# A change to a kernel

A Trainium2 kernel in raw Bass. Each change is traced through the code before it is run; then its result is given, and at the end why.

## The inputs

From the reference program:

~~~python
D_MODEL = 1024
BATCH = 1
SEQ = 512
DEPTH = 2
D_FF = 2816
MLSTM_HEADS = 4
MLSTM_HEAD_DIM = 64
MLSTM_WIDTH = MLSTM_HEADS * MLSTM_HEAD_DIM
MLSTM_CHUNK = 64
SSM_HEADS = 8
SSM_HEAD_DIM = 64
SSM_WIDTH = SSM_HEADS * SSM_HEAD_DIM
SSM_STATE = 128
SSM_GROUPS = 2
SSM_CONV = 4
SSM_CONV_DIM = SSM_WIDTH + 2 * SSM_GROUPS * SSM_STATE
SSM_CHUNK = 128
DIFF_HEADS = 4
DIFF_QK_DIM = 32
DIFF_V_DIM = 64
DIFF_WIDTH = DIFF_HEADS * DIFF_V_DIM
Q_BLOCK = 128
REL_BUCKETS = 32
REL_MAX_DIST = 128
D_MIX = MLSTM_WIDTH + SSM_WIDTH + DIFF_WIDTH
IN_SPLIT_SIZES = (MLSTM_WIDTH, MLSTM_WIDTH, MLSTM_WIDTH, MLSTM_WIDTH, MLSTM_HEADS, MLSTM_HEADS,
                  SSM_WIDTH, SSM_CONV_DIM, SSM_HEADS,
                  2 * DIFF_HEADS * DIFF_QK_DIM, 2 * DIFF_HEADS * DIFF_QK_DIM, DIFF_WIDTH)
D_IN = sum(IN_SPLIT_SIZES)
NORM_EPS = 1e-6
DEPTH_2 = 1
GRID_W = 64
CTX_LEN = 256
MIX_WIDTH = D_MODEL
DN_WIDTH = MIX_WIDTH // 2
DN_HEADS = 4
DN_HEAD_DIM = DN_WIDTH // DN_HEADS
def setup_inputs(seed=0):
    out = dict(first_inputs(seed))
    for name, value in second_inputs(seed + 1).items():
        if name != "x":
            out[name + "_2"] = value
    return out
def setup_inputs(seed=0):
    import zlib
    import numpy as np
    out = dict(_drawn_inputs(seed))
    spreads = {}
    factors = {'ssm_conv_b': 5.277,
     'ctx_2': 6.973,
     'c_ctx_2': 8.0,
     'b_mod_2': 8.0,
     'norm1_2': 8.0,
     'norm2_2': 8.0,
     'a_log_2': 3.73,
     'dn_norm_2': 8.0,
     'pool_scale_2': 4.297,
     'norm_f_2': 2.827}
    for name, (base, spread) in spreads.items():
        noise = np.random.default_rng([zlib.crc32(name.encode()), seed]).standard_normal(out[name].shape)
        drawn = base * np.exp(spread * noise) if base else spread * noise
        out[name] = __import__('jax').numpy.asarray(drawn.astype(out[name].dtype))
    for name, factor in factors.items():
        out[name] = (out[name] * factor).astype(out[name].dtype)
    return out
~~~

## The kernel

This version passes the check below. Parts that the changes do not touch are left out, as marked.

~~~python
import math
import numpy as np
import concourse.bass as bass
import concourse.mybir as mybir
from concourse.alu_op_type import AluOpType as ALU
F32 = mybir.dt.float32
FR = mybir.dt.float32r
U32 = mybir.dt.uint32
ACT = mybir.ActivationFunctionType
AX = mybir.AxisListType.X
T = 512
D = 1024
FF = 2816
# ... lines 14 to 19 left out
SLOT = 2048
CONSTS = ["ident", "one", "b32", "GT", "LE", "LT", "GE", "NEGU", "I2"]
def const_arrays():
    p = np.arange(128)[:, None]
    j = np.arange(128)[None, :]
    c = {
        "ident": p == j, "one": np.ones((128, 128)), "b32": (p // 32 == j // 32) / 32.0,
        "GT": p > j, "LE": p <= j, "LT": p < j, "GE": p >= j,
        "NEGU": np.where(p <= j, 0.0, BIG), "I2": p % 64 == j % 64,
    }
    k = np.concatenate([np.asarray(c[n], np.float32) for n in CONSTS], 1)
    sel = np.zeros((4, 4, 128), np.float32)
    for h in range(4):
        sel[h, h] = 1.0
    rel = 511 - np.arange(640)
    n = np.maximum(rel, 0)
    nf = np.maximum(n, 1).astype(np.float32)
    large = 16 + (np.log(nf / np.float32(16)) / np.float32(np.log(8.0)) * np.float32(16)).astype(np.int32)
# ... lines 38 to 44 stand in the diff
            return np.clip(q - w // 2, 0, m), np.clip(q - w // 2 + w, 0, m)
        lr, hr = bounds(8)
        lc, hc = bounds(64)
# ... lines 48 to 57 stand in the diff
ROWS = [(f"{n}{l}", w) for l in range(2) for n, w in
        (("gb_", 64), ("al_", 32), ("D_", 8), ("lam_", 128))] + [
    ("al2", 8), ("dtb2", 8), ("dn", 128)]
def offsets(spec):
    out, at = {}, 0
# ... lines 63 to 66 left out
class Count:
    def __init__(self, nc, name, k):
        self.sem, self.n, self.value, self.k = nc.alloc_semaphore(name), 0, {}, k
    def tick(self, key, by=1):
        self.n += by
        assert self.value.setdefault(key, self.n) == self.n, key
        return self.sem, by
    def at(self, key):
        return self.sem, (self.value.get(key, 1) if self.k.counting else self.value[key])
class Part:
    def __init__(self, count, name):
        self.count, self.name = count, name
    def tick(self, key, by=1):
        return self.count.tick((self.name, key), by)
    def at(self, key):
        return self.count.at((self.name, key))
# ... lines 83 to 85 left out
    def wait_ge(self, *points):
        for sem, v in points:
            if self.seen.get(sem.name, 0) < v:
                self.seen[sem.name] = v
                self.h.wait_ge(sem, v)
# ... lines 91 to 93 left out
class Ring:
    def __init__(self, k, name, slots, before=None):
        self.slots, self.count, self.released = slots, 0, {}
        self.landed = [k.count(f"{name}{i}") for i in range(len(slots))]
        self.before = before or {}
# ... lines 99 to 105 left out
    def free(self, e, n):
        i = self.place(n)
        if n >= len(self.slots):
            for c, key in self.released.get(self.last(n), ()):
                e.wait_ge(c.at(key))
        else:
            for c, key in self.before.get(i, ()):
                e.wait_ge(c.at(key))
    def load(self, e, n, src, w=SLOT):
# ... lines 115 to 117 left out
    def at(self, n):
        return self.landed[self.place(n)].at(n)
    def slot(self, n, w=SLOT):
        return self.slots[self.place(n)][:, 0:w]
class Once(Ring):
# ... lines 123 to 131 left out
    def load(self, e, n, src):
        i, c = self.place(n), 0
        self.free(e, n)
        for part in self.slots[i]:
            w = part.shape[1]
            e.h.dma_start(part, src[:, c:c + w]).then_inc(*self.landed[i].tick(n if c + w == SLOT else (n, c), 16))
            c += w
    def chunk(self, n, c):
        for part in self.slots[self.place(n)]:
# ... lines 141 to 143 left out
def mm(e, out, l, r, start=True, stop=True):
    return e.h.matmul(out, l, r, start=start, stop=stop)
# ... lines 146 to 149 left out
def tt(e, out, a, b, op):
    return e.h.tensor_tensor(out, a, b, op)
def ts(e, out, a, s1, op0, s2=None, op1=None):
    if op1 is None:
        return e.h.tensor_scalar(out, a, s1, None, op0)
    return e.h.tensor_scalar(out, a, s1, s2, op0, op1)
def stt(e, out, a, s, b, op0, op1):
    return e.h.scalar_tensor_tensor(out, a, s, b, op0, op1)
# ... lines 158 to 161 left out
def v3(ap, a):
    return ap.rearrange("p (a b) -> p a b", a=a)
def v4(ap, a, b):
    return ap.rearrange("p (a b c) -> p a b c", a=a, b=b)
# ... lines 166 to 175 left out
class Kernel:
    def __init__(self, nc, A, out_x):
        self.nc, self.A, self.out_x, self.counting = nc, A, out_x, True
# ... lines 179 to 181 left out
        self.bank = [nc.alloc_psum_tensor(f"ps{i}", [128, 512], F32) for i in range(8)]
        al = self.al
        self.ring = Ring(self, "w_landed", [al(SLOT) for _ in range(NSLOT)])
        self.kst = al(128 * len(CONSTS))
        self.K = {n: self.kst[:, i * 128:(i + 1) * 128] for i, n in enumerate(CONSTS)}
        self.CO = {n: i * 128 for i, n in enumerate(CONSTS)}
        self.sel = al(512)
# ... lines 189 to 202 left out
        self.b4f = al(2048)
# ... lines 204 to 216 left out
    def count(self, name):
        if name not in self.counts:
            self.counts[name] = Count(self.nc, name, self)
        return self.counts[name]
    def at(self, a, n, dt=F32):
        h = self.nc.alloc_sbuf_tensor_at(f"b{self.nbuf}", [128, n], dt, offset=MEM_AT + 4 * a)
        self.nbuf += 1
        self.where[h.name] = a
        return h[:, :]
# ... lines 226 to 232 left out
    def reset(self, to=None):
        self.top = self.base if to is None else to
    def fr(self, ap):
        return self.at(self.where[ap.tensor.name] + ap.offset, ap.shape[1], FR)
# ... lines 237 to 239 left out
    def col(self, n, i=0, w=1):
        return self.cols[:, self.coff[n][0] + i:self.coff[n][0] + i + w]
# ... lines 242 to 248 left out
class Stage:
    def __init__(self, k, kind, name):
        self.k, self.name = k, name
        self.P, self.S, self.V, self.G = (Part(k.count(f"{kind}_{n}"), name) for n in ("sums", "acts", "vecs", "pools"))
# ... lines 253 to 256 left out
    def enter(self, e):
        for c, key in self.before.ends:
            e.wait_ge(c.at(key))
    def sp(self, e):
        pass
    def pool(self, e):
        pass
class Item:
    def __init__(self, kind, n, half, src, tag, nf=8):
        self.kind, self.n, self.half, self.src, self.tag, self.nf = kind, n, half, src, tag, nf
class Dense(Stage):
    after, presplit = None, False
    def units(self):
        fr, region = self.k.fr, self.k.units
        self.uhi = [fr(region[:, 2048 * i:2048 * i + 1024]) for i in range(3)]
        self.ulo = [fr(region[:, 2048 * i + 1024:2048 * i + 2048]) for i in range(3)]
    def add(self, kind, src, w, tag, nf=8):
        n = self.k.ring.reserve(1)
        for half in range(2):
# ... lines 276 to 286 left out
    def first(self):
# ... lines 288 to 291 left out
        it = self.items[i]
        if it.half == 0:
            self.k.ring.load(e, it.n, *it.src)
    def views(self, i):
        it, u = self.items[i], (self.g0 + i) % 3
        slot = self.k.ring.slot(it.n, it.src[1])
# ... lines 298 to 306 left out
        it = self.items[i]
        return self.P.at(("sum", i + 1 if it.kind == "tok" and it.half == 0 else i))
    def split_act(self, e, i):
        hi, lo, src = self.views(i)
        e.wait_ge(self.k.ring.at(self.items[i].n))
# ... lines 312 to 317 left out
    def split_lo(self, e, i):
        hi, lo, src = self.views(i)
        e.wait_ge(self.S.at(("hi", i)))
        tt(e, lo, src, hi.bitcast(F32), ALU.subtract).then_inc(*self.lower(i).tick(("lo", i)))
# ... lines 322 to 329 left out
    def fm_pe(self, e, i, bank, n, src, ready, order=range(8)):
        hi, lo, _ = self.views(i)
# ... lines 332 to 337 left out
    def tok_pe(self, e, i, bank, src, ready, tiles=(0, 1)):
        half = self.items[i].half
        w = [self.views(j) for j in (i - half, i - half + 1)]
        for t in [2 * half + j for j in tiles]:
            c = slice(t * 128, t * 128 + 128)
            for k in range(8):
                hi, lo, _ = w[k // 4]
# ... lines 345 to 379 left out
    def norm_dve(self, e, bank, n):
        r = self.k.ms[:, 0:n // 128]
        e.wait_ge(self.P.at("norm"))
        ts(e, r, bank[:, 0:n // 128], 1.0 / D, ALU.mult, EPS, ALU.add).then_inc(*self.V.tick("mean"))
# ... lines 384 to 391 left out
    def scale_act(self, e, bank, n, dst, full=None):
# ... lines 393 to 400 left out
    def scale_dve(self, e, n, src, dst, scale_col, shift_col=None, full=None, behind=()):
        r = self.rstd[:, 0:n]
        e.wait_ge(self.S.at("rstd"))
        for k in range(9):
# ... lines 405 to 414 left out
            if k:
                j = k - 1
                e.wait_ge(self.S.at(("nhi", j)))
                tt(e, dst(j)[1], self.norm_tmp(j, n, full), dst(j)[0].bitcast(F32), ALU.subtract).then_inc(
# ... lines 419 to 447 left out
class Begin(Dense):
    def __init__(self, k):
        super().__init__(k, "begin", "start")
        self.items = []
        self.dma = {n: k.count(f"in_{n}") for n in ("cols", "k_const")}
# ... lines 453 to 458 left out
    def act(self, e):
        k, A, after = self.k, self.k.A, self.after
        e.h.dma_start(k.cols, A["cols"]).then_inc(*self.dma["cols"].tick(0, 16))
# ... lines 462 to 476 left out
        k, after = self.k, self.after
# ... lines 478 to 487 left out
class Modulation(Stage):
# ... lines 489 to 491 left out
        self.oh, self.rb, self.neg = al(640), al(4), al(640)
# ... lines 493 to 495 left out
        self.dma = {n: k.count(f"in_{n}") for n in ("k_oh", "rel_bias", "k_neg", "smallw", "k_sel", "rows", "F_out", "bias", "crow")}
# ... lines 497 to 509 left out
    def sp(self, e, name, i):
        k, A = self.k, self.k.A
# ... lines 512 to 524 left out
        k, B = self.k, self.k.bank
# ... lines 526 to 537 left out
    def act(self, e, name, i):
        k, A = self.k, self.k.A
# ... lines 540 to 589 left out
    def pool(self, e, name, i):
        k = self.k
        if name == "relout":
            e.wait_ge(self.V.at(("F", 1, 3)))
            e.h.dma_start(k.Fd.ap().rearrange("h p x -> p h x"), self.F).then_inc(*self.dma["F_out"].tick(0, 16))
            e.wait_ge(self.dma["F_out"].at(0))
            src = bass.AP(tensor=k.Fd, offset=127, ap=[[639, 128], [128 * 640, 4], [1, 512]])
            e.h.dma_start(k.bias4, src).then_inc(*self.dma["bias"].tick(0, 16))
        elif name == "MOD":
            self.consts(e)
# ... lines 600 to 664 left out
class Delta(Stage):
    SETUP = ("soft", "beta", "decay", "cum", "first")
    NAMES = ("ex", "kk", "tr", "lev0", "lev1", "lev2", "lev3", "lev4", "lev5", "Y", "off", "wu", "wS", "state")
    def __init__(self, k, name, nt, kT, Kt, Vt, qT, ab, O, groups, parts, al, host=None):
        super().__init__(k, "delta", name)
        self.ready, self.after = host is None, None
# ... lines 671 to 675 left out
        part = lambda a: [a[:, 128 * q:128 * q + 128] for q in range(m)]
# ... lines 677 to 685 left out
        self.B = k.bank[8 - m:]
# ... lines 687 to 718 left out
    def pool(self, e, *step):
        return self.pool_step(e, *step) if step else self.run(e, self.pool_step, self.after and self.after.early_pool)
# ... lines 721 to 725 left out
    def tile(self, step, j):
        return step if j < 4 else self.nt - 1 - step
# ... lines 728 to 731 left out
    def cs(self, step, j):
        return slice(self.tile(step, j) * 128, self.tile(step, j) * 128 + 128)
    def half(self, j):
        return (0, 64) if j < 4 else (64, 0)
    def pe_step(self, e, name, r):
        k, P, S, V, G, K = self.k, self.P, self.S, self.V, self.G, self.k.K
        nt, n8 = self.nt, 8 * self.nt
        s, J = self.rounds[r]
        R = (slice(0, 64), slice(64, 128))
# ... lines 741 to 841 left out
    def pair_pe(self, e, lev, s, pair):
        P, S, V = self.P, self.S, self.V
        R = (slice(0, 64), slice(64, 128))
        (L, M), (B, C) = ([x[j % self.m] for j in pair] for x in (self.LB, self.B))
# ... lines 846 to 862 left out
        k, P, S, V = self.k, self.P, self.S, self.V
# ... lines 864 to 922 left out
    def weights(self, e, r, j, part):
        K, s = self.k.K, self.rounds[r][0]
# ... lines 925 to 928 left out
    def dve_step(self, e, name, r):
        k, P, S, V, G, K = self.k, self.P, self.S, self.V, self.G, self.k.K
# ... lines 931 to 966 left out
        for j in J if name not in self.SETUP else ():
# ... lines 968 to 983 left out
            elif name[:3] == "lev" and (q % 2 or name != "lev0"):
                lev, T = int(name[3]), self.LB[q][:, 128:192]
# ... lines 986 to 998 left out
                    e.h.tensor_copy(self.TT[q][0:64, 0:64], B[0:64, 128:192]).then_inc(*V.tick((s, j, "T", 6)))
# ... lines 1000 to 1026 left out
        k, S, G = self.k, self.S, self.G
# ... lines 1028 to 1054 left out
class Context(Conv):
# ... lines 1056 to 1070 left out
        self.dma = k.count("in_ctx")
# ... lines 1072 to 1091 left out
        src, dst = (self.kT, self.Kt) if m < 2 else (self.vT, self.Vt)
# ... lines 1093 to 1095 left out
    def pool(self, e, name, i):
        pass
    def pe(self, e, name, i):
        k, P, S, V, B = self.k, self.P, self.S, self.V, self.k.bank
# ... lines 1100 to 1118 left out
        elif name == "turn":
            e.wait_ge(S.at(("raw", 7)), V.at(("cmean", 0)), V.at(("cfin", 3)))
            src, _ = self.turn(i)
# ... lines 1122 to 1126 left out
        k, P, S, V, B = self.k, self.P, self.S, self.V, self.k.bank
# ... lines 1128 to 1146 left out
        k, P, S, V, B = self.k, self.P, self.S, self.V, self.k.bank
# ... lines 1148 to 1175 left out
class FFN(Dense):
# ... lines 1177 to 1185 left out
        self.items, self.nt = [], 4
# ... lines 1187 to 1227 left out
    def pool(self, e):
        for name, i in self.steps():
            if name == "guest":
                self.guest.pool(e, *i)
            elif name == "nsplit":
                self.after.split_pool(e, i)
        yield
# ... lines 1235 to 1268 left out
    def pe(self, e):
        k, P, S, V = self.k, self.P, self.S, self.V
        for name, i in self.steps():
# ... lines 1272 to 1277 left out
            elif name == "sum":
# ... lines 1279 to 1290 left out
                else:
                    grp = it.tag[1]
                    hi, lo, _ = self.views(i)
# ... lines 1294 to 1301 left out
        k, P, S, V = self.k, self.P, self.S, self.V
# ... lines 1303 to 1336 left out
        k, P, S, V = self.k, self.P, self.S, self.V
# ... lines 1338 to 1380 left out
class Mixer(Dense):
# ... lines 1382 to 1384 left out
    def __init__(self, k, l):
# ... lines 1386 to 1400 left out
        cut = lambda at, n: r[:, at:at + n]
# ... lines 1402 to 1421 left out
        self.items = []
        win = k.A["win"][l]
        for kind, name, first, n in (("fm", "xbc", 2, 4), ("fm", "qk", 0, 2), ("tok", "V1", 8, 1), ("fm", "dqk", 6, 2),
                                     ("tok", "dv", 12, 1), ("tok", "z", 10, 2), ("tok", "mo", 9, 1)):
            for i in range(n):
                self.add(kind, win[first + i], SLOT, (name, i))
        self.np = len(self.items)
        for blk in range(4):
# ... lines 1430 to 1433 left out
    def out_pe(self, e, j, places):
# ... lines 1435 to 1437 left out
        hi, lo, _ = self.views(i)
# ... lines 1439 to 1456 left out
    def raw_pe(self, e, i, blocks):
        hi, lo, _ = self.views(i)
# ... lines 1459 to 1486 left out
    THIRDS = ((0, 4, 10, 16), (0, 5, 11, 16))
# ... lines 1488 to 1595 left out
    def put(self, i):
        kind, blk, half = self.items[i].tag
# ... lines 1598 to 1624 left out
    def pe(self, e):
        k, P, S, V, G, K, B = self.k, self.P, self.S, self.V, self.G, self.k.K, self.k.bank
# ... lines 1627 to 1793 left out
    def third_pe(self, e, i, m):
        half = self.items[i].half
# ... lines 1796 to 1798 left out
        cut = self.THIRDS[half]
        for n in range(cut[m], cut[m + 1]):
            t, c = n // 8, n % 8
            j = i - half + c // 4
            hi, lo, _ = self.views(j)
# ... lines 1804 to 1810 left out
        k, P, S, V, B = self.k, self.P, self.S, self.V, self.k.bank
# ... lines 1812 to 1844 left out
        P, S, V, B = self.P, self.S, self.V, self.k.bank
# ... lines 1846 to 1863 left out
        P, S, V, B = self.P, self.S, self.V, self.k.bank
# ... lines 1865 to 1884 left out
    def act(self, e):
        k, P, S, V, G, B = self.k, self.P, self.S, self.V, self.G, self.k.bank
        self.enter(e)
        for name, i in self.steps():
# ... lines 1889 to 2037 left out
            elif name == "parts":
                e.wait_ge(P.at(("turn", {0: 1, 6: 7}.get(i, i))))
                act(e, self.op(i)[0], B[self.turn_bank(i)][:, :], ACT.Copy, scale=k.col(f"yw_{self.l}", i)).then_inc(
                    *S.tick(("yhi", i)))
            yield
    def tap_act(self, e, n):
# ... lines 2044 to 2048 left out
        act(e, self.cvt[n % 4], self.xbc[:, n, 0:512], ACT.Identity, k.col(f"cb_{self.l}", n), k.cols[:, w:w + 1]).then_inc(
# ... lines 2050 to 2059 left out
    def dve(self, e):
        k, P, S, V, K, B, G = self.k, self.P, self.S, self.V, self.k.K, self.k.bank, self.G
        self.enter(e)
        for name, i in self.steps():
# ... lines 2064 to 2108 left out
            elif name == "mA":
                h = i
                e.wait_ge(P.at(("pv", h - 2)) if h >= 2 else P.at(("ssd", 7)), V.at(("Es", 7, 3)))
                for s in range(4):
# ... lines 2113 to 2118 left out
                    tt(e, self.dg[x], B[7][:, s0:s0 + 128], K["NEGU"], ALU.add).then_inc(*V.tick(("dg", h, s)))
# ... lines 2120 to 2132 left out
            elif name == "dsum":
                e.wait_ge(P.at(("dsum", i)))
                ts(e, self.dcol[:, 16 * i:16 * i + 16], B[6 if i < 3 else 7][:, 0:16], EPS, ALU.add).then_inc(*V.tick(("dmean", i)))
# ... lines 2136 to 2150 left out
            elif name == "sA":
# ... lines 2152 to 2160 left out
                tt(e, v3(self.dg2[x], 4), v3(B[2 + x][:, :], 4), K["NEGU"].unsqueeze(1).to_broadcast([128, 4, 128]),
                   ALU.subtract).then_inc(*V.tick(("dg2", h)))
# ... lines 2163 to 2174 left out
            elif name == "sroot":
                ms = self.sms
                e.wait_ge(S.at(("ssq", 1, 3)))
                ts(e, ms, ms, 1.0 / 256, ALU.mult, EPS, ALU.add).then_inc(*V.tick("smean"))
                e.wait_ge(V.at("smean"))
                e.h.reciprocal(ms, ms).then_inc(*V.tick("srec"))
            elif name == "snorm":
                g = i
                e.wait_ge(S.at("srs"))
                for t in range(4):
                    y, c = self.Yg(t, g), 4 * g + t
                    ts(e, y, y, self.sms[:, c:c + 1], ALU.mult).then_inc(*V.tick(("snorm", t, g)))
            elif name == "parts":
                e.wait_ge(P.at(("turn", i)), S.at(("yhi", i)))
                stt(e, self.op(i)[1], B[self.turn_bank(i)][:, :], k.col(f"yw_{self.l}", i), self.op(i)[0].bitcast(F32), ALU.mult,
                    ALU.subtract).then_inc(*V.tick(("ylo", i)))
            yield
    def rms_dve(self, e, i, Y, ms, which, there):
        V, S, l = self.V, self.S, self.l
# ... lines 2194 to 2198 left out
        if i == 4:
# ... lines 2200 to 2202 left out
            ts(e, ms, ms, 1.0 / 64, ALU.mult, EPS, ALU.add).then_inc(*V.tick((which, "mean")))
# ... lines 2204 to 2215 left out
    def pool(self, e):
        k, V, G, S = self.k, self.V, self.G, self.S
        self.enter(e)
        for name, i in self.steps():
# ... lines 2220 to 2223 left out
            elif name == "gates":
# ... lines 2225 to 2230 left out
                ts(e, self.u1, self.e1, 1.0, ALU.add).then_inc(*G.tick("gu"))
                e.wait_ge(G.at("gu"))
                ts(e, self.d1, self.u1, -1.0, ALU.add).then_inc(*G.tick("gd"))
                e.wait_ge(G.at("gd"))
                tt(e, self.e1, self.e1, self.d1, ALU.subtract).then_inc(*G.tick("ge"))
                ts(e, self.SPx, self.SPx, 0.0, ALU.max).then_inc(*G.tick("relu"))
# ... lines 2237 to 2246 left out
                ts(e, self.X[:, :, 4:12], self.X[:, :, 4:12], -1.0, ALU.mult).then_inc(*G.tick("X"))
            elif name == "cum":
                e.wait_ge(S.at("Bg"))
                tt(e, self.cc, self.G1[:, :, 0:4], self.Bg, ALU.subtract).then_inc(*G.tick("cc"))
# ... lines 2251 to 2272 left out
        k, S, V = self.k, self.S, self.V
# ... lines 2274 to 2281 left out
        S, V = self.S, self.V
# ... lines 2283 to 2285 left out
    def gate_dve(self, e, name):
        k, P, S, V, B = self.k, self.P, self.S, self.V, self.k.bank
# ... lines 2288 to 2293 left out
        elif name == "mt":
# ... lines 2295 to 2302 left out
            tt(e, lam[:, 4:5], lam[:, 2:3], lam[:, 3:4], ALU.subtract).then_inc(*V.tick("lamdiff"))
            e.wait_ge(V.at("lamdiff"))
            ts(e, lam[:, 5:6], lam[:, 4:5], self.lam_init, ALU.add).then_inc(*V.tick("lam"))
class Mixer2(Conv):
    def __init__(self, k):
# ... lines 2308 to 2313 left out
        self.gate, self.ab = v3(al(2048), 4), v3(al(64), 4)
        vTf, tmpf = al(2048), al(2048)
        self.vT = self.O = v3(vTf, 4)
        self.poolT = v3(tmpf, 4)
# ... lines 2318 to 2330 stand in the diff
                          (8, "ut"), (9, "ut")):
            self.add("fm" if kind == "fm" else "tok", w[blk], SLOT, (kind, blk))
        self.number()
        self.last_gate = max(i for i, it in enumerate(self.items) if it.tag[0] == "gate")
        self.nbox = k.ring.reserve(4)
        self.ends = [(self.V, "O"), (self.S, ("mT", 3)), (self.P, ("pool", 3))]
    def sp(self, e):
        for i in range(len(self.items)):
            self.load_sp(e, i)
        for g in range(4):
            self.k.ring.load(e, self.nbox + g, self.k.A["k_box"][g])
        yield
    def steps(self):
        yield from self.first()
        yield "norm", 0
        pend, fin = [], []
        for i, it in enumerate(self.items):
            late = it.kind == "tok" and it.half
# ... lines 2349 to 2371 left out
            if it.tag[0] == "fm":
# ... lines 2373 to 2375 left out
                if self.scale(c) is not None:
# ... lines 2377 to 2385 left out
        for g in range(4):
            yield "box", g
# ... lines 2388 to 2390 left out
    def conv_of(self, i):
        it = self.items[i]
        return 2 * it.tag[1] + it.half
    def tok_to(self, i):
# ... lines 2395 to 2400 stand in the diff
        return [src[:, i, t * 128:t * 128 + 128] for i in range(4)], dst[:, t, :]
    def pe(self, e):
        k, P, S, V, B = self.k, self.P, self.S, self.V, self.k.bank
        self.enter(e)
        for name, i in self.steps():
# ... lines 2406 to 2409 left out
            elif name == "sum" and i > 1:
# ... lines 2411 to 2416 left out
                else:
                    old = [j for j in range(i) if self.items[j].kind == "tok" and self.items[j].half == it.half]
                    if old:
                        e.wait_ge(S.at(("tok", old[-1])))
# ... lines 2421 to 2436 left out
            elif name == "turn":
                if i < 4:
                    e.wait_ge(S.at(("tok", len(self.items) - 1)))
# ... lines 2440 to 2443 left out
                src, _ = self.turn(i)
                for c in range(4):
                    e.wait_ge(self.conv_done(4 + 4 * (i // 4) + c))
                    p = k.tr(e, B[i % 6][:, c * 128:c * 128 + 128], src[c])
# ... lines 2448 to 2463 stand in the diff
                e.wait_ge(S.at(("mT", i)), self.dma.at(0))
                if i >= 2:
                    e.wait_ge(V.at(("pool", i - 2)))
                mm(e, B[b][:, :], self.poolw[:, i * 128:i * 128 + 128], self.mT[:, i, :]).then_inc(*P.tick(("pool", i)))
            yield
    def pair_pe(self, e):
# ... lines 2470 to 2472 left out
        for c in range(8):
            e.wait_ge(self.V.at(("h", c)))
            for i in range(2):
                hi, lo, _ = w[i]
                p = mm3(e, self.k.bank[4 + i][:, :], (hi[:, c, :], lo[:, c, :]), self.hp(c), c == 0, c == 7)
                if c == 7:
                    p.then_inc(*self.P.tick(("sum", i)))
    def act(self, e):
# ... lines 2481 to 2486 stand in the diff
            elif name == "norm":
                self.split_act(e, 2)
                self.norm_act(e, B[7], 512)
# ... lines 2490 to 2494 left out
            elif name == "sum":
# ... lines 2496 to 2499 left out
                else:
                    e.wait_ge(P.at(("sum", i)))
                    half = 0.5 if it.tag[0] == "gate" else 1.0
                    act(e, self.tok_to(i), v3(B[it.half][:, :], 2), ACT.Copy, scale=half).then_inc(*S.tick(("tok", i)))
# ... lines 2504 to 2507 left out
            elif name == "gate":
                e.wait_ge(S.at(("tok", self.last_gate - 1 + i // 2)), P.at("small_tr"))
# ... lines 2510 to 2515 left out
            elif name == "box":
                e.wait_ge(P.at(("box", i)), V.at(("conv", 11, 3)))
                e.h.copy(self.mT[:, i, :], B[2 * (i % 2)][:, :]).then_inc(*S.tick(("mT", i)))
            yield
    def dve(self, e):
        k, P, S, V, B = self.k, self.P, self.S, self.V, self.k.bank
# ... lines 2522 to 2524 left out
        for name, i in self.steps():
            if name == "split":
                self.split_dve(e, i)
            elif name == "norm":
# ... lines 2529 to 2531 left out
                for c in range(9):
# ... lines 2533 to 2537 left out
                    if c:
                        hi, lo = self.hp(c - 1)
                        e.wait_ge(S.at(("nhi", c - 1)))
                        stt(e, lo, k.two[(c - 1) % 2], k.MOD[:, c - 1, 0:1], hi.bitcast(F32), ALU.add, ALU.subtract).then_inc(
# ... lines 2542 to 2561 left out
                e.wait_ge(P.at(("turn", i)))
                e.h.tensor_copy(self.turn(i)[1], B[i % 6][:, :]).then_inc(*V.tick(("turn", i)))
            elif name == "O":
                e.wait_ge(P.at(("turn", 7)))
# ... lines 2566 to 2573 stand in the diff
        super().__init__(k, "outb", "outb")
        self.m, self.nt, self.delta = m, 4, delta
        self.ms = k.oms
        at = k.where[m.O.tensor.name]
# ... lines 2578 to 2581 left out
        self.dma = k.count("in_router")
        tail = k.at(k.where[k.sw.tensor.name], 1024)
        cut = lambda a: [k.fr(a[:, 512 * i:512 * i + 512]) for i in range(a.shape[1] // 512)]
        self.ohi = cut(k.hTf[:, 1024:3072]) + cut(m.qkf[:, 2048:4096])
        self.olo = cut(m.qkf[:, 0:2048]) + cut(k.hTf[:, 0:1024]) + cut(tail)
        self.units()
        self.items = []
        for blk in range(4):
            self.add("fm", k.A["wout2"][0, blk], SLOT, ("out", blk))
# ... lines 2591 to 2622 left out
    def mean_dve(self, e, t):
# ... lines 2624 to 2626 left out
        ts(e, ms, ms, 1.0 / 128, ALU.mult, EPS, ALU.add).then_inc(*self.V.tick(("mean", t)))
# ... lines 2628 to 2639 left out
    def early_act(self, e, name, i):
# ... lines 2641 to 2646 left out
        elif name == "pool":
            e.wait_ge(self.delta.P.at((3, self.delta.rounds[3][1][-1], "kk")))
            e.h.copy(self.op(4 + i)[0], self.m.poolT[:, i, :]).then_inc(*self.S.tick(("yhi", 4 + i)))
# ... lines 2650 to 2654 left out
    def early_pool(self, e, name, i):
# ... lines 2656 to 2662 left out
        elif name == "pool":
            e.wait_ge(self.V.at(("normed", 11)), self.S.at(("yhi", 4 + i)))
            tt(e, self.op(4 + i)[1], self.m.poolT[:, i, :], self.op(4 + i)[0].bitcast(F32), ALU.subtract).then_inc(
                *self.G.tick(("ylo", 4 + i)))
    def part_pe(self, e, i, order, start, stop):
        hi, lo, _ = self.views(i)
# ... lines 2669 to 2676 left out
    def pe(self, e):
        k, P, S, V, B = self.k, self.P, self.S, self.V, self.k.bank
# ... lines 2679 to 2688 left out
        for i in range(8):
# ... lines 2690 to 2692 left out
            if i == 1:
                e.wait_ge(V.at("wsum"))
                mm(e, B[7][:, 0:16], k.K["one"], self.wsum).then_inc(*P.tick("base"))
# ... lines 2696 to 2704 left out
    def act(self, e):
        k, P, S, V, B = self.k, self.P, self.S, self.V, self.k.bank
# ... lines 2707 to 2711 left out
        e.h.dma_start(self.wr, v3(k.A["smallw"][:, 384:512], 8)).then_inc(*self.dma.tick(0, 16))
# ... lines 2713 to 2724 left out
    def dve(self, e):
        k, P, S, V, B = self.k, self.P, self.S, self.V, self.k.bank
# ... lines 2727 to 2730 left out
        for c in range(4):
            e.wait_ge(S.at(("yhi", c)))
            tt(e, self.op(c)[1], B[c][:, :], self.op(c)[0].bitcast(F32), ALU.subtract).then_inc(*V.tick(("ylo", c)))
        for i in range(8):
# ... lines 2735 to 2740 left out
            if i == 0:
                e.wait_ge(self.dma.at(0))
# ... lines 2743 to 2751 left out
class Experts(Dense):
# ... lines 2753 to 2755 left out
        at = k.where[k.units.tensor.name]
# ... lines 2757 to 2778 left out
        self.oh = [k.fr(x) for x in k.two]
        self.xt = [self.xe, later_a[:, 0:1024], later_b[:, 0:1024], later_b[:, 1024:2048]]
        self.rows = [later_a[:, 1024:1536], later_a[:, 1536:2048], k.two[0], self.iot]
        half = lambda a: [a[:, 0:SLOT], a[:, SLOT:2 * SLOT]]
# ... lines 2783 to 2789 left out
        self.dma = {n: k.count(f"d_{n}") for n in ("h",)}
        self.gat = [k.count(f"gather{i}") for i in range(8)]
        self.ring = Once(k, "e_landed", self.slots, (8, 15, 16))
# ... lines 2793 to 2799 left out
        self.ring.before[7] = [(self.before.G, ("gate", 3))]
        self.ring.before[8] = [(self.before.V, ("normed", 15))]
# ... lines 2802 to 2804 left out
        self.ring.before[13] = self.ring.before[14] = self.ring.before[15] = [(self.before.P, ("sum", 7))]
        self.ring.before[16] = [(self.P, ("ht", 7))]
        self.ring.before[17] = self.ring.before[18] = self.ring.before[19] = [(self.gat[0], 0)]
# ... lines 2808 to 2823 left out
    def wide_pe(self, e, pr, m, bank, src, halves=(0, 1)):
        for kh in halves:
            n = 24 * pr + 4 * m + 2 * kh
            e.wait_ge(self.ring.at(n), self.ring.at(n + 1))
# ... lines 2828 to 2845 left out
    def y_pe(self, e, pr):
        P, V = self.P, self.V
        for c in range(8):
            e.wait_ge(V.at(("ye", pr, 1)), V.at(("oh", pr)))
# ... lines 2850 to 2855 left out
            mm(e, b[:, :], self.ylo[:, f], self.oh[pr % 2], False, True).then_inc(*P.tick(("y", pr, c)))
# ... lines 2857 to 2875 left out
        S, V = self.S, self.V
# ... lines 2877 to 2889 left out
        k, P, S, V, B = self.k, self.P, self.S, self.V, self.k.bank
# ... lines 2891 to 2902 left out
        for src, rev, b, name in ((self.vals, self.rev[:, 64:128], 0, "vT"), (self.idxf, self.rev[:, 0:64], 2, "ixT")):
# ... lines 2904 to 2957 left out
    def act(self, e):
        k, P, S, V, B = self.k, self.P, self.S, self.V, self.k.bank
# ... lines 2960 to 2970 left out
        for pr in range(8):
            x = pr % 2
            for h in range(2):
# ... lines 2974 to 2977 left out
                if pr == 7 and h == 0:
                    e.wait_ge(V.at(("oh", 7)))
# ... lines 2980 to 3022 left out
    def final_mean(self, e, g):
        V = self.V
# ... lines 3025 to 3028 left out
        ts(e, m, m, 1.0 / D, ALU.mult, EPS, ALU.add).then_inc(*V.tick(("mean", g)))
        e.wait_ge(V.at(("mean", g)))
        e.h.reciprocal(m, m).then_inc(*V.tick(("recip", g)))
    def final_dve(self, e):
        P, S, V, B = self.P, self.S, self.V, self.k.bank
        for h in range(2):
# ... lines 3035 to 3042 left out
            tt(e, self.ylo[:, cs], t, self.yhi[:, cs].bitcast(F32), ALU.subtract).then_inc(*V.tick(("ylo", h)))
# ... lines 3044 to 3060 left out
    def xT_dve(self, e, pr):
        P, V = self.P, self.V
        if pr >= 2:
            e.wait_ge(P.at(("y", pr - 2, 7)))
        ts(e, self.oh[pr % 2], self.iot, self.ixf[:, pr:pr + 1], ALU.is_equal).then_inc(*V.tick(("oh", pr)))
# ... lines 3066 to 3076 left out
    def dve(self, e):
        k, P, S, V, B, lg, mx = self.k, self.P, self.S, self.V, self.k.bank, self.lg, self.mx
# ... lines 3079 to 3081 left out
        ts(e, r, B[7][:, 0:4], 1.0 / D, ALU.mult, EPS, ALU.add).then_inc(*V.tick("mean"))
# ... lines 3083 to 3092 left out
        tt(e, lg, lg, bc, ALU.subtract).then_inc(*V.tick("shifted"))
# ... lines 3094 to 3115 left out
        ts(e, self.rev[0:32, 0:64], self.idxf[0:32, 63::-1], self.later[0:32, :], ALU.add).then_inc(*V.tick("idxf"))
# ... lines 3117 to 3124 left out
        tt(e, self.ixf, B[2][:, 0:8], self.far[:, 8:16], ALU.subtract).then_inc(*V.tick("apart"))
# ... lines 3126 to 3131 left out
        ts(e, self.vT, self.best, 0.5, ALU.mult).then_inc(*V.tick("vT"))
        e.wait_ge(V.at("ixf"), self.G.at("iota"))
        self.xT_dve(e, 0)
        for pr in range(8):
# ... lines 3136 to 3138 left out
            for h in range(2):
                e.wait_ge(S.at(("tanh", pr, h)))
                t = self.ex[h]
                stt(e, t, t, 1.0, B[2 * h][:, :], ALU.add, ALU.mult).then_inc(*V.tick(("silu", pr, h)))
                e.wait_ge(V.at(("silu", pr, h)), P.at(("w", pr, 2 * h + 1, 1)))
# ... lines 3144 to 3151 left out
            for h in range(2):
                cs = slice(h * 512, h * 512 + 512)
                e.wait_ge(S.at(("ye", pr, h)), V.at("vT"))
                stt(e, self.ylo[:, cs], B[4 + h][:, :], self.vT[:, pr:pr + 1], self.yhi[:, cs].bitcast(F32), ALU.mult,
                    ALU.subtract).then_inc(*V.tick(("ye", pr, h)))
        yield
    def pool(self, e):
        k, P, V, G = self.k, self.P, self.V, self.G
        self.enter(e)
        e.h.iota(self.iot, [[1, 512]], base=0, channel_multiplier=0, allow_small_or_imprecise_dtypes=True).then_inc(
            *G.tick("iota"))
        e.h.iota(self.later[0:32, :], [[1, 1]], base=0, channel_multiplier=1, allow_small_or_imprecise_dtypes=True).then_inc(
            *G.tick("row"))
        e.wait_ge(G.at("row"))
        ts(e, self.later[0:32, :], self.later[0:32, :], 16.0, ALU.is_ge, 256.0, ALU.mult).then_inc(*G.tick("later"))
        e.wait_ge(self.dma["h"].at(3), V.at("ixT"))
        for pr in range(8):
            if pr:
                e.wait_ge(P.at(("xT", pr - 1, 1)))
            e.h.indirect_dma_start(self.xe, None, k.hd.ap(),
                                   bass.IndirectOffsetOnAxis(ap=self.ixT[:, pr:pr + 1], axis=0)).then_inc(
                *self.gat[pr].tick(0, 16))
        yield
def build(nc, A, out_x):
    k = Kernel(nc, A, out_x)
    first = FFN(k, 0, "n1_0", Modulation)
# ... lines 3178 to 3193 left out
    d.after = MixerOut(k, m, d)
# ... lines 3195 to 3197 left out
        b.before = a
# ... lines 3199 to 3238 left out
def lay_out(i):
# ... lines 3240 to 3249 left out
    for j, (n, l) in enumerate(pairs):
        cut = [0, 768, 1536, 2304, FF] if j == 0 else [0, 512, 1280, 2048, FF]
# ... lines 3252 to 3263 left out
    o["crow"] = np.tile(np.concatenate([f(i["c_2"])[0].reshape(-1), f(i["c_ctx_2"]).reshape(-1)])[None], (128, 1))
    for n, k in (("eg", "w_gate_2"), ("eu", "w_up_2"), ("ed", "w_down_2")):
        w = f(i[k])[0]
        o[n] = w.reshape(16, 2, 4, 128, 2, 512).transpose(0, 4, 1, 3, 2, 5).reshape(64, 128, 2048)
    k8 = lambda a: a.reshape(8, 128, -1).transpose(1, 0, 2).reshape(128, -1)
    sm = [np.concatenate([w_[:, 1024:1032], w_[:, 2568:2576]], 1) for w_ in f(i["w_in"])]
    o["smallw"] = np.concatenate([k8(sm[0]), k8(sm[1]), k8(w2[:, 1536:1552]), k8(f(i["w_router_2"])[0])], 1)
    o["poolw"] = f(i["pool_w_2"])[0].transpose(1, 0, 2).reshape(128, 512)
    c8 = lambda a: a.reshape(-1, 128).T
    cols, rows = {}, {}
    for l in range(2):
# ... lines 3275 to 3277 left out
        cols[f"cw_{l}"] = f(i["ssm_conv_w"])[l].reshape(4, 8, 128).transpose(2, 1, 0).reshape(128, 32)
        cols[f"cb_{l}"] = c8(f(i["ssm_conv_b"])[l])
        cols[f"qw_{l}"] = np.tile(f(i["diff_q_norm_w"])[l].reshape(64), 2)[:, None]
        cols[f"kw_{l}"] = np.tile(f(i["diff_k_norm_w"])[l].reshape(64), 2)[:, None]
        gb = np.concatenate([f(i["mlstm_gate_bias"])[l].reshape(8), f(i["ssm_dt_bias"])[l]])
# ... lines 3283 to 3287 left out
        rows[f"lam_{l}"] = f(i["diff_lambda"])[l].reshape(128)
# ... lines 3289 to 3291 left out
    cols["cw2"] = f(i["conv_w_2"])[0].reshape(4, 12, 128).transpose(2, 1, 0).reshape(128, 48)
    cols["psc"] = c8(f(i["pool_scale_2"])[0])
    cols["bmod"] = c8(f(i["b_mod_2"])[0])
    rows["al2"] = f(i["a_log_2"])[0].reshape(8)
    rows["dtb2"] = f(i["dt_bias_2"])[0].reshape(8)
    rows["dn"] = f(i["dn_norm_2"])[0]
    o["cols"] = np.concatenate([cols[n] for n, _ in COLS], 1)
    o["rows"] = np.tile(np.concatenate([rows[n] for n, _ in ROWS])[None], (128, 1))
# ... lines 3300 to 3306 stand in the diff
    from concourse.bass_utils import run_bass_kernel_spmd as _run
    nc = _bacc.Bacc("TRN2", target_bir_lowering=False, num_devices=1)
    arrays = {"in_" + n: a for n, a in lay_out(inputs).items()}
    A = {n[3:]: nc.dram_tensor(n, a.shape, mybir.dt.from_np(a.dtype), kind="ExternalInput").ap()
         for n, a in arrays.items()}
    out = nc.dram_tensor("out_x", (T, D), F32, kind="ExternalOutput").ap()
    build(nc, A, out)
    r = _run(nc, [arrays], core_ids=[0])
    return r.results[0]["out_x"].reshape(1, T, D)
~~~

## The check

Each version is built for the chip and then run in the instruction-level simulator with its race detector on. The run must end, and the outputs must be finite and agree with the reference within bounds. A version can fail by a data race, a semaphore race, a deadlock, NaN or inf, wrong values, a read of memory that it has not written, or a refusal by the build. The simulator fills memory that was never written with NaN and refuses most reads of bytes that still belong to an earlier tile.

## Change 1, to the kernel above

~~~diff
--- before.py
+++ after.py
@@ -38,7 +38,7 @@
     bucket = np.where(n < 16, n, np.minimum(large, 31))
     oh = ((bucket[None, :] == np.arange(32)[:, None]) & (rel >= 0)[None, :]).astype(np.float32)
     neg = np.tile(np.where(rel < 0, np.float32(-BIG), np.float32(0.0)), (128, 1))
-    box = np.zeros((4, 512, 512), np.float32)
+    box, inv = np.zeros((4, 512, 512), np.float32), np.zeros((4, 512))
     for g, w in enumerate((2, 4, 8, 16)):
         def bounds(m):
             q = np.arange(m)
@@ -48,10 +48,10 @@
         R = ((np.arange(8)[None] >= lr[:, None]) & (np.arange(8)[None] < hr[:, None])) * 1.0
         C = ((np.arange(64)[None] >= lc[:, None]) & (np.arange(64)[None] < hc[:, None])) * 1.0
         cnt = ((hr - lr)[:, None] * (hc - lc)[None, :]).astype(np.float64).reshape(512)
-        K = np.kron(R, C) / cnt[:, None] - np.eye(512)
-        box[g] = K.T
+        box[g] = (np.kron(R, C) - np.diag(cnt)).T
+        inv[g] = 1.0 / cnt
     box = box.reshape(4, 4, 128, 512).transpose(0, 2, 1, 3).reshape(4, 128, 2048)
-    return k, sel.reshape(4, 512), oh, neg.astype(np.float32), np.ascontiguousarray(box)
+    return k, sel.reshape(4, 512), oh, neg.astype(np.float32), np.ascontiguousarray(box), np.tile(inv.reshape(1, 2048), (128, 1)).astype(np.float32)
 COLS = [(f"{n}{l}", w) for l in range(2) for n, w in
         (("n1_", 8), ("nm_", 8), ("n2_", 8), ("cw_", 32), ("cb_", 8), ("qw_", 1), ("kw_", 1), ("yw_", 8))] + [
     ("norm1", 8), ("norm2", 8), ("cw2", 48), ("psc", 4), ("bmod", 48), ("normf", 8)]
@@ -2318,13 +2318,16 @@
         self.utf, self.rawf = al(2048), al(2064)
         self.ut, self.mT, raw = v3(self.utf, 4), v3(self.rawf[:, 0:2048], 4), v3(self.rawf, 4)
         self.poolw = al(512)
+        self.uhi4 = k.fr(tmpf).rearrange("p (g t c) -> p t g c", g=4, t=4)
+        self.ulo4 = k.fr(self.utf).rearrange("p (t g c) -> p t g c", g=4, t=4)
+        self.inv = v3(k.b4f, 4)
         self.Kt, self.Vt = v3(k.low[:, 0:2048], 4), v3(k.low[:, 2048:4096], 4)
         self.units()
         self.hp = k.parts(k.hTf, k.low)
         self.conv_init(raw, 512, [tmpf[:, 512 * i:512 * i + 512] for i in range(4)], 0,
                        lambda i: (self.qT, self.kT, self.vT)[i // 4][:, i % 4, :],
                        lambda i: (128.0 ** -0.5, 1.0, None)[i // 4])
-        self.dma = k.count("in_poolw")
+        self.dma, self.dma_inv = k.count("in_poolw"), k.count("in_inv")
         self.items = []
         w = k.A["win2"]
         for blk, kind in ((0, "fm"), (1, "fm"), (6, "gate"), (2, "fm"), (3, "fm"), (7, "gate"), (4, "fm"), (5, "fm"),
@@ -2395,6 +2398,20 @@
         kind, blk, half = self.items[i].tag
         h = blk % 2
         return (self.gate if kind == "gate" else self.ut)[:, 2 * half:2 * half + 2, h * 256:h * 256 + 256]
+    def cut(self, i):
+        _, blk, half = self.items[i].tag
+        return slice(2 * half, 2 * half + 2), slice(2 * (blk % 2), 2 * (blk % 2) + 2)
+    def reach(self, g, t):
+        w = 2 << g
+        return slice(64 * max(0, 2 * t - w // 2 + 1), 64 * min(8, 2 * t + 2 + w // 2))
+    def box_pe(self, e, g, bank, bx):
+        wide = sorted(range(4), key=lambda t: self.reach(g, t).start - self.reach(g, t).stop)
+        for part in (self.uhi4, self.ulo4):
+            for t in wide:
+                first = part is self.uhi4 and t == wide[0]
+                c = slice(0, 512) if first else self.reach(g, t)
+                p = mm(e, bank[:, c], part[:, t, g, :], bx[:, t, c], first, part is self.ulo4 and t == wide[3])
+        return p
     def turn(self, m):
         t = m % 4
         src, dst = (self.kT, self.Kt) if m < 4 else (self.vT, self.Vt)
@@ -2448,16 +2465,14 @@
                 p.then_inc(*P.tick(("turn", i)))
             elif name == "box":
                 n = self.nbox + i
-                bx = v3(k.ring.slot(n), 4)
+                bx = v3(k.fr(k.ring.slot(n)), 4)
                 a = 2 * (i % 2)
-                e.wait_ge(k.ring.at(n))
+                e.wait_ge(k.ring.at(n), self.G.at(("ulo", len(self.items) - (3 if i < 2 else 1))))
                 if i >= 2:
                     e.wait_ge(S.at(("mT", i - 2)))
                 else:
                     e.wait_ge(S.at(("turn", 7)), V.at(("turn", 6)))
-                for t in range(4):
-                    p = mm(e, B[a][:, :], self.ut[:, t, i * 128:i * 128 + 128], bx[:, t, :], t == 0, t == 3)
-                p.then_inc(*P.tick(("box", i)))
+                self.box_pe(e, i, B[a], bx).then_inc(*P.tick(("box", i)))
                 k.ring.released[n] = [(P, ("box", i))] + (self.delta.ends if i >= 2 else [])
             elif name == "pool":
                 b = 2 * (i % 2) + 1
@@ -2481,6 +2496,7 @@
         k, P, S, V, B = self.k, self.P, self.S, self.V, self.k.bank
         self.enter(e)
         e.h.dma_start(self.poolw, k.A["poolw"]).then_inc(*self.dma.tick(0, 16))
+        e.h.dma_start(k.b4f, k.A["k_inv"]).then_inc(*self.dma_inv.tick(0, 16))
         for name, i in self.steps():
             if name == "split":
                 self.split_act(e, i)
@@ -2566,8 +2582,20 @@
                 e.h.memset(self.O.rearrange("p a b -> p (a b)"), 0.0).then_inc(*V.tick("O"))
                 self.delta.dve_step(e, "first", 0)
             elif name == "pool":
-                e.wait_ge(P.at(("pool", i)))
-                ts(e, self.poolT[:, i, :], B[2 * (i % 2) + 1][:, :], k.col("psc", i), ALU.mult).then_inc(*V.tick(("pool", i)))
+                e.wait_ge(P.at(("pool", i)), self.dma_inv.at(0))
+                stt(e, self.poolT[:, i, :], B[2 * (i % 2) + 1][:, :], k.col("psc", i), self.inv[:, i, :], ALU.mult,
+                    ALU.mult).then_inc(*V.tick(("pool", i)))
+            yield
+    def pool(self, e):
+        S, V, G = self.S, self.V, self.G
+        for i, it in enumerate(self.items):
+            if it.tag[0] == "ut":
+                t, g = self.cut(i)
+                src = v4(self.utf, 4, 4)[:, t, g, :]
+                e.wait_ge(S.at(("tok", i)), V.at(("silu", 11)))
+                e.h.tensor_copy(self.uhi4[:, t, g, :], src).then_inc(*G.tick(("uhi", i)))
+                e.wait_ge(G.at(("uhi", i)))
+                tt(e, self.ulo4[:, t, g, :], src, self.uhi4[:, t, g, :].bitcast(F32), ALU.subtract).then_inc(*G.tick(("ulo", i)))
             yield
 class MixerOut(Dense):
     def __init__(self, k, m, delta):
@@ -3300,7 +3328,7 @@
     o["rel_bias"] = f(i["rel_bias"])
     o["xt"] = k8(f(i["x"])[0].T)
     o["ctxt"] = k8(f(i["ctx_2"])[0].T)
-    o["k_const"], o["k_sel"], o["k_oh"], o["k_neg"], o["k_box"] = const_arrays()
+    o["k_const"], o["k_sel"], o["k_oh"], o["k_neg"], o["k_box"], o["k_inv"] = const_arrays()
     return {n: np.ascontiguousarray(a) for n, a in o.items()}
 def kernel(**inputs):
     import concourse.bacc as _bacc
~~~

### Trace

1. Hunks in order.
- `const_arrays`: `box[g]` becomes `(kron(R, C) - diag(cnt)).T`, small integers; new `inv` of `1/cnt`, tiled to [128, 2048].
- `Mixer2.__init__`: `uhi4` is an FR view of `tmpf` (memory order g, t, c); `ulo4` is an FR view of `utf` (order t, g, c); `inv` views `k.b4f`; new count `in_inv`.
- New `cut`, `reach`, `box_pe`.
- PE "box": `bx` is an FR view of the ring slot; new wait on `G ("ulo", len-3 or len-1)`; 8 matmuls into `B[0]` or `B[2]`.
- ACT: new DMA of `k_inv` into `k.b4f`, after `self.enter(e)`.
- DVE "pool": `stt` that also multiplies by `inv`, waits on `dma_inv`; new `pool` generator on GpSimd writes `uhi4` and `ulo4`.
- `lay_out`: `k_inv` added.

2. Arithmetic. Old: `mT[c, i] = sum_j u[j, c] * (kron[i, j]/cnt[i] - eye)`. New: the same times `cnt[i]`. The "pool" matmul contracts over partitions, so column i keeps the factor, and `inv[:, g, i]` removes it. Shapes are [128, 512] on all three operands; one tensor input is PSUM, `psc` is a pointer scalar. The value matches.

3. `reach`. Tile t holds grid rows 2t and 2t+1. Output row q uses row r when q-w/2 <= r < q+w/2, so q lies in [2t-w/2+1, 2t+2+w/2), the formula in the code.
- g=0 (w=2): t0 rows [0,3), t1 [2,5), t2 [4,7), t3 [6,8); `wide` = 0,1,2,3.
- g=1 (w=4): t0 [0,4), t1 [1,6), t2 [3,8), t3 [5,8); `wide` = 1,2,0,3.
- g=3 (w=16): every tile [0,8).
The diagonal rows 2t and 2t+1 lie inside each range. No nonzero column is dropped.

4. PSUM flags. The first matmul has `start=True` over columns 0:512, M=128, so every bit of the bank is set after it; the other 7 add on subranges without start. The Trainium skill, "PSUM — Partial Sum Buffer", states that a matmul without `first_mm` adds where the bit is set. Correct accumulation. The widths are multiples of 64, at most 512. The tick rides on the last matmul.

5. Indices. Items come two per block, 10 blocks, so 20 items; "ut" items are 16, 17 (blk 8) and 18, 19 (blk 9). `tok_to` writes `ut[:, 2*half:2*half+2, h*256:h*256+256]`, which is t in 2 tiles and g in {2h, 2h+1}; `cut` gives the same, taking the tag's third field as in `tok_to`. Box 0 and 1 need g 0,1 and all t: items 16 and 17; the wait is `("ulo", 17)`. Box 2 and 3 wait `("ulo", 19)`. Does tick 17 cover item 16? The G count rises 1..8 over uhi16, ulo16, uhi17, ulo17 and so on, all from one engine; value 4 needs all four increments. Closed.

6. `uhi4` over `tmpf`. Who else uses `tmpf`? In `Mixer2`, the conv temporaries and `poolT`. Pool writes after `V.at(("silu", 11))`; the last reader of the conv temporaries stands in lines left out. `poolT[:, i, :]` covers words 512i to 512i+512, exactly `uhi4[:, :, g=i, :]` by the (g t c) order. DVE writes it after `P ("pool", i)`, which follows `S ("mT", i)`, which follows `P ("box", i)`, the PE readers of that group, which follows the Pool `tt` that read it. Group i+1 is untouched. Ordered.

7. In-place `ulo4`. `src` and `ulo4[:, t, g, :]` are the same bytes with the same pattern. The copy reads `src`, then `e.wait_ge(G.at(("uhi", i)))` precedes the `tt`. ACT writes of item 18 touch g 2,3, disjoint from items 16 and 17. Each partition stays on its own Q7 core. Closed by that wait. `pool` has no `enter`, but `S ("tok", 16)` follows ACT's `enter`.

8. FR operands. GpSimd already writes an FR `lo` in `MixerOut.early_pool`; here it also writes FR through `tensor_copy`, SBUF only, no PSUM. The box DMA still targets the F32 slot from `k.ring.load`, so it does not cast on SP. The Trainium skill, "DMA: Bandwidth & Descriptors", says an FR destination always casts, and that is avoided here. PE then reads those bytes under a fresh FR handle from `k.fr`. The entries are integers up to 128 in size, so a reduced mantissa holds them exactly. Is an FR read of DMA-written F32 bytes under another name legal? The Trainium skill does not say. `Experts` writes `self.oh` directly as FR and is no evidence; the allocation of the `Once` slots is left out. In the printed Dense code each FR operand is written under its own FR handle by an engine (`hi`, `lo`), and ring slots are always read as F32 `src`. `bx` is the printed exception: `self.at` creates tensor `b{nbuf}` that nothing ever writes under that name; the bytes were written under the slot's name.

9. Test of step 8 against the check's wording: the simulator refuses most reads of bytes that still belong to an earlier tile. The DMA wrote the ring slot tensor; the PE reads a new tensor at the same address. Passing code reads `hi.bitcast(F32)`, the same tensor, when it needs another dtype, and never the reverse through a new handle in the printed lines. `Delta` receives `Kt`, `Vt` as views of the same handles that wrote them. For `ulo4`, the `tt` writes under the FR name before PE reads it under that name, so that one holds; item 18's `src` was written by ACT under `utf`, also consistent. `uhi4` is written and read under one name; `poolT` is written by DVE under `tmpf` before `MixerOut` reads it. Only `bx` is read under a name without a writer. The first such read is box 0's first matmul, `bx[:, 0, 0:512]`, on every schedule.

10. `k.b4f`. The DMA follows `self.enter(e)`, which waits on the previous stage's ends; `bias4` was read in the earlier Mixer stages. Whether another stage uses `b4f` during Mixer2, as expert slot or otherwise, stands in lines left out. DVE reads under the DMA's name after `dma_inv.at(0)` = 16, its own semaphore with one DMA.

11. Deadlock. PE box waits on Pool, which waits on `S ("tok", i)` and `V ("silu", 11)`; both come before "turn" and "box" in the step order. Whether `build` drives `Mixer2.pool` as a generator stands in lines left out. No cycle appears in the printed lines.

12. Weighing. Values and PSUM flags close on printed lines. The `b4f` DMA is a possible race resting on unseen lines. The read of `bx` through a new handle that has no writer is met on every schedule at box 0, and ranks first. A build refusal of an unrounded FR operand is the alternative form. The forecast is a refused read of bytes held by another tensor.

Verdict before the run: it reads memory that it has not written, or goes out of bounds (chance of passing: 35 in 100).

### Result

The version read memory that it had not written, or went out of bounds.

~~~text
RuntimeError: Attempt to read data for sbuf tensor b358_24212 (id: 365) accessed memory that's potentially conflicting with
  - b0_50 (line 222, 
~~~

## Why change 1 failed

Another version passed the same check. Against the failing version:

~~~diff
--- before.py
+++ after.py
@@ -2336,6 +2336,7 @@
         self.number()
         self.last_gate = max(i for i, it in enumerate(self.items) if it.tag[0] == "gate")
         self.nbox = k.ring.reserve(4)
+        self.bx = [v3(k.fr(k.ring.slot(self.nbox + g)), 4) for g in range(4)]
         self.ends = [(self.V, "O"), (self.S, ("mT", 3)), (self.P, ("pool", 3))]
     def sp(self, e):
         for i in range(len(self.items)):
@@ -2465,14 +2466,13 @@
                 p.then_inc(*P.tick(("turn", i)))
             elif name == "box":
                 n = self.nbox + i
-                bx = v3(k.fr(k.ring.slot(n)), 4)
                 a = 2 * (i % 2)
-                e.wait_ge(k.ring.at(n), self.G.at(("ulo", len(self.items) - (3 if i < 2 else 1))))
+                e.wait_ge(self.G.at(("bx", i)), self.G.at(("ulo", len(self.items) - (3 if i < 2 else 1))))
                 if i >= 2:
                     e.wait_ge(S.at(("mT", i - 2)))
                 else:
                     e.wait_ge(S.at(("turn", 7)), V.at(("turn", 6)))
-                self.box_pe(e, i, B[a], bx).then_inc(*P.tick(("box", i)))
+                self.box_pe(e, i, B[a], self.bx[i]).then_inc(*P.tick(("box", i)))
                 k.ring.released[n] = [(P, ("box", i))] + (self.delta.ends if i >= 2 else [])
             elif name == "pool":
                 b = 2 * (i % 2) + 1
@@ -2587,9 +2587,12 @@
                     ALU.mult).then_inc(*V.tick(("pool", i)))
             yield
     def pool(self, e):
-        S, V, G = self.S, self.V, self.G
-        for i, it in enumerate(self.items):
-            if it.tag[0] == "ut":
+        k, S, V, G, n = self.k, self.S, self.V, self.G, len(self.items)
+        for name, i in (("bx", 0), ("bx", 1), ("ut", n - 4), ("ut", n - 3), ("bx", 2), ("ut", n - 2), ("ut", n - 1), ("bx", 3)):
+            if name == "bx":
+                e.wait_ge(k.ring.at(self.nbox + i))
+                e.h.tensor_copy(self.bx[i], v3(k.ring.slot(self.nbox + i), 4)).then_inc(*G.tick(("bx", i)))
+            else:
                 t, g = self.cut(i)
                 src = v4(self.utf, 4, 4)[:, t, g, :]
                 e.wait_ge(S.at(("tok", i)), V.at(("silu", 11)))
~~~

The change makes the box matmuls read `bx = v3(k.fr(k.ring.slot(n)), 4)`. `k.fr` calls `self.at`, which allocates a new tensor `b{nbuf}` at the slot's address. The bytes were written by `self.k.ring.load(e, self.nbox + g, self.k.A["k_box"][g])` under the slot's own F32 tensor, and nothing writes under the new name. The message reports a read of `b358_24212` in memory that is potentially conflicting with `b0_50`. `b0` is likely the first ring slot, since `self.ring` is the first printed SBUF allocation, and `b358` is likely one of the `bx` handles; the message names neither. The rule comes from the check and the message: most reads are refused where another tensor still owns the bytes. The kernel before the change read `v3(k.ring.slot(n), 4)`, under the writer's name.

The passing version allocates `self.bx` once. GpSimd waits on `k.ring.at(self.nbox + i)` and runs `tensor_copy(self.bx[i], v3(k.ring.slot(self.nbox + i), 4))` in place, and PE waits on `("bx", i)`. That gives the FR name a writer and so meets the ownership rule.

The failing read was ordered by `k.ring.at(n)`, so the data had landed. Whether PE needs an engine-written float32r operand is open; harm on a chip is unsettled (not run).

The trace in hindsight. The forecast was right. Steps 8 and 9 decided it: `bx` is a new handle with no writer under its name.

Step 8 limits "ring slots are always read as F32 `src`" to the printed Dense code, and no printed line there contradicts it. The old box matmul in `Mixer2` read its slot directly as `bx[:, t, :]`, also in F32 under the slot's name, which agrees with the finding.

Steps 9 and 12 place the refusal at box 0; the message gives no box index, so this is unconfirmed. The result settles that the build accepts the FR operand and that `pool` is driven. Steps 6, 10 and 11 rested on left-out lines; the `b4f` DMA stands unchanged in the passing version, which the simulator accepts.

To carry over. When a change reads a buffer through a helper that allocates a second tensor at the same address, such as `k.fr`, find the instruction that writes those bytes under the new tensor before the first read; a DMA into the original tensor does not count for this simulator.
